# A change to a kernel

A Trainium2 kernel in Tile for eight cores. Each change is traced through the code before it is run; then its result is given, and at the end why.

## The inputs

From the reference program:

~~~python
D_MODEL = 1024
BATCH = 1
SEQ = 256
DEPTH = 2
HEAD_DIM = 64
MOBA_HEADS = 8
MOBA_BLOCK = 256
MOBA_TOPK = 3
SB_HEADS = 8
MLA_HEADS = 8
MLA_Q_LORA = 256
MLA_KV_LORA = 128
MLA_NOPE = 64
MLA_ROPE = 32
MLA_V = 64
MLA_QK = MLA_NOPE + MLA_ROPE
ROPE_THETA = 500000.0
PARTIAL_ROT = HEAD_DIM // 4
Q_BLOCK = 128
D_FF = 2816
N_BRANCH = 3
BRANCH_W = 512
N_SUB = 3
EPS = 1e-6
MOBA_W = MOBA_HEADS * HEAD_DIM
SB_W = SB_HEADS * HEAD_DIM
SPLIT_1 = 3 * MOBA_W
SPLIT_2 = SPLIT_1 + 3 * SB_W
SPLIT_3 = SPLIT_2 + MLA_Q_LORA
SPLIT_4 = SPLIT_3 + MLA_KV_LORA
SPLIT_5 = SPLIT_4 + MLA_ROPE
N_IN = SPLIT_5 + N_BRANCH * D_MODEL
kernel_name = 'hybrid_moba_stickbreak_mla_macaron'
_drawn_inputs = setup_float32
def setup_float32(seed: int = 0) -> dict:
    key = jax.random.key(0)
    ks = jax.random.split(key, 20)
    f32 = jnp.float32
    nrm = lambda k, shape, fan: jax.random.normal(k, shape, f32) * fan ** -0.5
    return {
        'x': jax.random.normal(ks[0], (BATCH, SEQ, D_MODEL), f32),
        'c': jax.random.normal(ks[1], (BATCH, D_MODEL), f32),
        'ada_w': 0.2 * nrm(ks[2], (DEPTH, D_MODEL, N_SUB * 3 * D_MODEL), D_MODEL),
        'ada_b': 0.01 * jax.random.normal(ks[3], (DEPTH, N_SUB * 3 * D_MODEL), f32),
        'norm_pre': 1.0 + 0.05 * jax.random.normal(ks[4], (DEPTH, N_SUB, D_MODEL), f32),
        'norm_post': 1.0 + 0.05 * jax.random.normal(ks[5], (DEPTH, N_SUB, D_MODEL), f32),
        'ffn_w_gate': nrm(ks[6], (DEPTH, 2, D_MODEL, D_FF), D_MODEL),
        'ffn_w_up': nrm(ks[7], (DEPTH, 2, D_MODEL, D_FF), D_MODEL),
        'ffn_w_down': nrm(ks[8], (DEPTH, 2, D_FF, D_MODEL), D_FF),
        'mix_w_in': nrm(ks[9], (DEPTH, D_MODEL, N_IN), D_MODEL),
        'mix_b_gate': 0.1 * jax.random.normal(ks[10], (DEPTH, N_BRANCH, D_MODEL), f32),
        'mla_q_norm': 1.0 + 0.05 * jax.random.normal(ks[11], (DEPTH, MLA_Q_LORA), f32),
        'mla_w_uq': nrm(ks[12], (DEPTH, MLA_Q_LORA, MLA_HEADS * MLA_QK), MLA_Q_LORA),
        'mla_kv_norm': 1.0 + 0.05 * jax.random.normal(ks[13], (DEPTH, MLA_KV_LORA), f32),
        'mla_w_ukv': nrm(ks[14], (DEPTH, MLA_KV_LORA, MLA_HEADS * (MLA_NOPE + MLA_V)), MLA_KV_LORA),
        'mix_w_branch': nrm(ks[15], (DEPTH, N_BRANCH, BRANCH_W, D_MODEL), BRANCH_W),
        'mix_w_out': nrm(ks[16], (DEPTH, D_MODEL, D_MODEL), D_MODEL),
    }
def setup_float32(seed=0):
    import zlib
    import numpy as np
    out = dict(_drawn_inputs(seed))
    spreads = {}
    factors = {'mla_q_norm': 4.768}
    for name, (base, spread) in spreads.items():
        noise = np.random.default_rng([zlib.crc32(name.encode()), seed]).standard_normal(out[name].shape)
        drawn = base * np.exp(spread * noise) if base else spread * noise
        out[name] = __import__('jax').numpy.asarray(drawn.astype(out[name].dtype))
    for name, factor in factors.items():
        out[name] = (out[name] * factor).astype(out[name].dtype)
    return out
def setup_inputs():
    return {k: jnp.asarray(v).astype(jnp.bfloat16) for k, v in setup_float32(0).items()}
~~~

## The kernel

This version passes the check below.

~~~python
import numpy as np
import ml_dtypes
from concourse import mybir
import concourse.bass as bass
from contextlib import ExitStack
BF = mybir.dt.bfloat16
F32 = mybir.dt.float32
I32 = mybir.dt.int32
ALU = mybir.AluOpType
AF = mybir.ActivationFunctionType
AX = mybir.AxisListType
RANKS = ("core_a", "core_b", "hbm")
RG = [list(range(8))]
D = 1024
T = 128
KT = 8
EPS = 1e-6
THETA = 500000.0
GCLAMP = -40.0
NEG = -1e30
WINDOW = 4
def input_shard_spec():
    return {
        "c": (None, RANKS),
        "ada_w": (None, RANKS, None),
        "ffn_w_gate": (None, None, None, RANKS),
        "ffn_w_up": (None, None, None, RANKS),
        "ffn_w_down": (None, None, RANKS, None),
        "mix_b_gate": (None, None, RANKS),
        "mla_w_uq": (None, None, RANKS),
        "mla_w_ukv": (None, None, RANKS),
        "mix_w_branch": (None, None, None, RANKS),
        "mix_w_out": (None, RANKS, None),
    }
def _tables():
    pos = np.arange(256, dtype=np.float32)
    def angles(n):
        inv = np.power(np.float32(THETA), -np.arange(0, n, 2, dtype=np.float32) / np.float32(n))
        return (pos[:, None] * inv[None, :]).astype(np.float32)
    ap, am = angles(16), angles(32)
    cosp = np.concatenate([np.cos(ap), np.cos(ap)], 1).T
    sinp = np.concatenate([-np.sin(ap), np.sin(ap)], 1).T
    cosm = np.concatenate([np.cos(am), np.cos(am)], 1).T
    sinm = np.concatenate([-np.sin(am), np.sin(am)], 1).T
    tab = np.zeros((128, 256), np.float32)
    tab[0:16] = sinp
    tab[32:48] = sinp
    tab[64:96] = cosm
    tab[96:128] = sinm
    return tab, np.ascontiguousarray(cosp.astype(np.float32))
def kernel(tc, ins, outs):
    with tc.manual_schedule():
        _body(tc, ins, outs)
def _body(tc, ins, outs):
    nc = tc.nc
    V, A, P, G, SP = nc.vector, nc.scalar, nc.tensor, nc.gpsimd, nc.sync
    out = outs[0]
    A.preload_act_table_set("natural_log_exp_and_others")
    ii = np.arange(128)
    ident_np = np.eye(128, dtype=np.float32)
    ones_np = np.ones((128, 128), np.float32)
    causal_np = np.where(ii[None, :] <= ii[:, None], 0.0, NEG).astype(np.float32)
    strict_np = np.where(ii[None, :] < ii[:, None], 0.0, NEG).astype(np.float32)
    cst_np = np.concatenate([ident_np, ones_np, causal_np, strict_np], 1).astype(ml_dtypes.bfloat16)
    tab_np, cosp_np = _tables()
    cst_d = nc.inline_tensor(cst_np, name="cst_bf16")
    tab_d = nc.inline_tensor(tab_np, name="rope_tab")
    cosp_d = nc.inline_tensor(cosp_np, name="rope_cosp")
    pid = SP.partition_id()
    with ExitStack() as es:
        one = es.enter_context(tc.tile_pool(name="one", bufs=1))
        wk = es.enter_context(tc.tile_pool(name="wk", bufs=1))
        pp = es.enter_context(tc.tile_pool(name="pp", bufs=8, space=bass.MemoryType.PSUM))
        def ps(shape, dt=F32):
            return pp.tile(shape, dt, name="ps", tag="ps")
        chain = []
        def load(dst, src):
            d = SP.dma_start(out=dst, in_=src)
            chain.append(d)
            if len(chain) > WINDOW:
                tc.add_manual_dep(d.ins, chain[-1 - WINDOW].ins.name,
                                  mybir.DependencyInfo(mybir.DependencyClass.Sync, mybir.DependencyReason.DATA),
                                  reason="bounds the queue that an exchange waits behind")
        c_t = one.tile([128, 1], BF, name="c_t")
        A.dma_start(out=c_t[:], in_=ins["c"][0, :].rearrange("(p o) -> p o", o=1))
        ada = {}
        def load_ada(l, s):
            if s == 0:
                ada[l] = one.tile([128, 9216], BF, name="ada", tag="ada")
            for j in range(s * 4, s * 4 + 4):
                load(ada[l][:, j * 768:(j + 1) * 768], ins["ada_w"][l, :, j * 768:(j + 1) * 768])
        load_ada(0, 0)
        cst = one.tile([128, 4, 128], BF, name="cst")
        A.dma_start(out=cst[:].rearrange("p a b -> p (a b)"), in_=cst_d[:, :])
        ident, ones, causal, strict = (cst[:, i, :] for i in range(4))
        vin = []
        for i in range(2):
            t = one.tile([128, 128], BF, name=f"vin{i}")
            A.dma_start(out=t[0:72, :], in_=ins["ada_b"][i, :].rearrange("(r f) -> r f", f=128))
            src = ins["norm_pre"] if i == 0 else ins["norm_post"]
            A.dma_start(out=t[72:120, :], in_=src[:, :, :].rearrange("l s (k f) -> (l s k) f", f=128))
            vin.append(t)
        A.dma_start(out=vin[0][120:126, :], in_=ins["mix_b_gate"][:, :, :].rearrange("l n f -> (l n) f"))
        A.dma_start(out=vin[1][120:124, :], in_=ins["mla_q_norm"][:, :].rearrange("l (k f) -> (l k) f", f=128))
        A.dma_start(out=vin[1][124:126, :], in_=ins["mla_kv_norm"][:, :])
        xn_in = []
        for h in range(2):
            t = one.tile([128, D], BF, name=f"xin{h}", tag=f"bx{h}")
            load(t[:], ins["x"][0, h * 128:(h + 1) * 128, :])
            xn_in.append(t)
        xo_in = one.tile([32, D], BF, name="xo_in")
        for h in range(2):
            load(xo_in[h * 16:(h + 1) * 16, :], ins["x"][0, bass.ds(pid * 16 + h * 128, 16), :])
        wg, wu, wd = {}, {}, {}
        def load_gu(l, f):
            wg[l, f] = one.tile([128, KT, 352], BF, name="wg", tag=f"wg{(l * 2 + f) % 3}")
            wu[l, f] = one.tile([128, KT, 352], BF, name="wu", tag=f"wu{(l * 2 + f) % 3}")
            for w, nm in ((wg, "ffn_w_gate"), (wu, "ffn_w_up")):
                src = ins[nm][l, f].rearrange("(k p) c -> p k c", p=128)
                for k in range(0, KT, 2):
                    load(w[l, f][:, k:k + 2, :], src[:, k:k + 2, :])
        def load_d(l, f):
            wd[l, f] = one.tile([128, 3, D], BF, name="wd", tag=f"wd{(l * 2 + f) % 3}")
            V.memset(wd[l, f][0:32, 2, :], 0.0)
            for m in range(2):
                load(wd[l, f][:, m, :], ins["ffn_w_down"][l, f, m * 128:(m + 1) * 128, :])
            load(wd[l, f][32:128, 2, :], ins["ffn_w_down"][l, f, 256:352, :])
        wqk, wr, wl, wgt, wb1, wb2, wo, wuq, wukv = ({} for _ in range(9))
        def load_mix(l):
            w_in = ins["mix_w_in"][l].rearrange("(k p) c -> p k c", p=128)
            wuq[l] = one.tile([128, 2, 128], BF, name=f"wuq{l}")
            load(wuq[l][:, :, 0:96], ins["mla_w_uq"][l].rearrange("(k p) c -> p k c", p=128))
            wukv[l] = one.tile([128, 128], BF, name=f"wukv{l}")
            load(wukv[l][:], ins["mla_w_ukv"][l])
            wl[l] = one.tile([128, KT, 416], BF, name=f"wl{l}")
            for k in range(0, KT, 2):
                load(wl[l][:, k:k + 2, :], w_in[:, k:k + 2, 3072:3488])
            wqk[l] = one.tile([128, KT, 3, 2, 64], BF, name=f"wqk{l}")
            for t in range(3):
                for b in range(2):
                    load(wqk[l][:, :, t, b, :], w_in[:, :, bass.ds(pid * 64 + (b * 1536 + t * 512), 64)])
            wgt[l] = one.tile([128, KT, 3, 128], BF, name=f"wgt{l}")
            for n in range(3):
                for k in range(0, KT, 4):
                    load(wgt[l][:, k:k + 4, n, :], w_in[:, k:k + 4, bass.ds(pid * 128 + (3488 + n * 1024), 128)])
            wb1[l] = one.tile([128, 8, 128], BF, name=f"wb1{l}")
            wb2[l] = one.tile([64, 8, 128], BF, name=f"wb2{l}")
            for n in range(2):
                load(wb1[l][n * 64:(n + 1) * 64, :, :], ins["mix_w_branch"][l, n].rearrange("(r p) c -> p r c", p=64))
            load(wb2[l][:], ins["mix_w_branch"][l, 2].rearrange("(r p) c -> p r c", p=64))
            wo[l] = one.tile([128, D], BF, name=f"wo{l}")
            load(wo[l][:], ins["mix_w_out"][l])
        def prep_mix(l):
            wr[l] = one.tile([128, KT, 128], BF, name=f"wr{l}")
            for k in range(2):
                V.tensor_scalar(wuq[l][:, k, 0:96], wuq[l][:, k, 0:96], vec[1][:, 120 + l * 2 + k:121 + l * 2 + k],
                                96.0 ** -0.5, ALU.mult, ALU.mult)
            V.tensor_scalar(wukv[l][:], wukv[l][:], vec[1][:, 124 + l:125 + l], None, ALU.mult)
            V.tensor_copy(wuq[l][:, :, 96:112], wuq[l][:, :, 80:96])
            V.tensor_copy(wuq[l][:, :, 112:128], wuq[l][:, :, 64:80])
            V.tensor_copy(wr[l][:, :, 64:96], wl[l][:, :, 384:416])
            V.tensor_copy(wr[l][:, :, 96:112], wl[l][:, :, 400:416])
            V.tensor_copy(wr[l][:, :, 112:128], wl[l][:, :, 384:400])
            for t in range(2):
                V.memset(wr[l][:, :, t * 32 + 16:t * 32 + 32], 0.0)
                V.tensor_copy(wr[l][:, :, t * 32:t * 32 + 8], wqk[l][:, :, t, 0, 8:16])
                V.tensor_copy(wr[l][:, :, t * 32 + 8:t * 32 + 16], wqk[l][:, :, t, 0, 0:8])
        load_gu(0, 0)
        load_ada(0, 1)
        load_d(0, 0)
        tab = one.tile([128, 256], F32, name="tab")
        load(tab[:], tab_d[:, :])
        cosp = one.tile([16, 256], F32, name="cosp")
        load(cosp[:], cosp_d[:, :])
        load_mix(0)
        load_ada(0, 2)
        load_gu(0, 1)
        load_d(0, 1)
        hrec = [one.tile([128, 8, 128], BF, name=f"hrec{h}") for h in range(2)]
        yrec = [one.tile([128, 8, 128], BF, name=f"yrec{h}") for h in range(2)]
        yg1 = [one.tile([128, 8, T], BF, name=f"yga{h}") for h in range(2)]
        yg2 = [one.tile([64, 8, T], BF, name=f"ygb{h}") for h in range(2)]
        frec = [one.tile([128, D], BF, name=f"frec{h}") for h in range(2)]
        mrec = [one.tile([128, 8, n], F32, name=f"mrec{i}") for i, n in enumerate((24, 24, 24, 72))]
        shared = [t[:] for t in hrec + yrec + yg1 + yg2 + frec + mrec]
        cc = es.enter_context(tc.collective(replica_groups=RG, shared_outs=shared, sems=40))
        sem_i = [0]
        def next_sem():
            sem_i[0] += 1
            return cc.sems[sem_i[0] - 1]
        def send(dst, src, **kw):
            s = next_sem()
            inc = cc.remote_dma_broadcast_einops(dst, src, remote_sem=s, **kw)
            cc.wait_inc(s, inc, acquire=[dst])
        pe = [0.0]
        def mm(o, lhsT, rhs, start=True, stop=True, n=128):
            P.matmul(o, lhsT=lhsT, rhs=rhs, start=start, stop=stop)
            pe[0] += 0.055 if n > 32 else 0.025
        def tr(o, i, idn):
            P.transpose(o, i, idn)
            pe[0] += 0.06
        eps = one.tile([128, 1], F32, name="eps")
        V.memset(eps[:], EPS)
        vec = []
        def sigmoid_exp(dst, src, e):
            A.activation(e, src, AF.Exp, scale=-1.0)
            A.activation(e, e, AF.Ln, bias=1.0)
            A.activation(dst, e, AF.Exp, scale=-1.0)
        cact = one.tile([128, 1], BF, name="cact")
        cc0 = one.tile([128, 1], F32, name="cc0")
        V.tensor_scalar(cc0[:], c_t[:], GCLAMP, None, ALU.max)
        ce = one.tile([128, 1], F32, name="ce")
        csg = one.tile([128, 1], F32, name="csg")
        sigmoid_exp(csg[:], cc0[:], ce[:])
        V.tensor_tensor(cact[:], csg[:], c_t[:], ALU.mult)
        bgate = one.tile([128, 6], F32, name="bgate")
        def vectors():
            for i in range(2):
                pt = ps([128, 128], BF)
                tr(pt[:, 0:126], vin[i][0:126, :], ident[0:126, 0:126])
                t = one.tile([128, 126], F32, name=f"vec{i}")
                V.tensor_copy(t[:], pt[:, 0:126])
                vec.append(t)
            V.tensor_copy(bgate[:], vec[0][:, 120:126])
            for l in range(2):
                for s in (0, 2):
                    o = 72 + (l * 3 + s) * 8
                    V.tensor_scalar(vec[1][:, o:o + 8], vec[1][:, o:o + 8], 0.5, None, ALU.mult)
        mod = [one.tile([128, 72], F32, name=f"mod{l}") for l in range(2)]
        Sx = [one.tile([128, 24], F32, name=f"Sx{l}") for l in range(2)]
        Gx = [one.tile([128, 24], F32, name=f"Gx{l}") for l in range(2)]
        def ada_mm(i, l, j0, j1):
            n = j1 - j0
            pm = ps([128, 512])
            for j in range(n):
                mm(pm[:, j:j + 1], ada[l][:, (j0 + j) * 128:(j0 + j + 1) * 128], cact[:])
            ms = one.tile([128, n], F32, name=f"ms{i}")
            V.tensor_copy(ms[:], pm[:, 0:n])
            send(mrec[i][:], ms[:], repeat="R p f -> S p R f")
        def ada_fin(i, l, j0, j1):
            V.tensor_reduce(mod[l][:, j0:j1], mrec[i][:].rearrange("p r j -> p j r"), AX.X, ALU.add)
            V.tensor_tensor(mod[l][:, j0:j1], mod[l][:, j0:j1], vec[l][:, j0:j1], ALU.add)
            for s in range(j0 // 24, j1 // 24):
                o = 72 + (l * 3 + s) * 8
                V.scalar_tensor_tensor(Sx[l][:, s * 8:s * 8 + 8], mod[l][:, s * 24 + 8:s * 24 + 16], 1.0,
                                       vec[0][:, o:o + 8], ALU.add, ALU.mult)
                V.scalar_tensor_tensor(Gx[l][:, s * 8:s * 8 + 8], mod[l][:, s * 24 + 16:s * 24 + 24], 1.0,
                                       vec[1][:, o:o + 8], ALU.add, ALU.mult)
        def rsqrt(dst, src, scale):
            A.activation(dst, src, AF.Ln, scale=scale, bias=eps[:])
            A.activation(dst, dst, AF.Exp, scale=-0.5)
        x_own = [one.tile([128, KT, 16], F32, name=f"x_own{h}") for h in range(2)]
        h0 = [None, None]
        def first_h():
            ss = wk.tile([128, 2], F32, name="ss0")
            r = wk.tile([128, 2], F32, name="ss1")
            pt = []
            for h in range(2):
                junk = wk.tile([128, D], BF, name="junk", tag=f"ysrc{h}")
                A.activation(junk[:], xn_in[h][:], AF.Square, accum_out=ss[:, h:h + 1])
            rsqrt(r[:], ss[:], 1.0 / D)
            for h in range(2):
                xs = xn_in[h]
                V.tensor_scalar(xs[:], xs[:], r[:, h:h + 1], None, ALU.mult)
                p = [ps([128, 4, 128], BF), ps([128, 4, 128], BF)]
                for k in range(KT):
                    tr(p[k % 2][:, k // 2, :], xs[:, k * 128:(k + 1) * 128], ident)
                pt.append(p)
            po = ps([128, KT, 32], BF)
            for k in range(KT):
                tr(po[:, k, :], xo_in[:, k * 128:(k + 1) * 128], ident[0:32, 0:32])
            for h in range(2):
                V.tensor_copy(x_own[h][:], po[:, :, h * 16:(h + 1) * 16])
            ada_fin(0, 0, 0, 24)
            for h in range(2):
                ht = one.tile([128, KT, T], BF, name=f"h0{h}", tag=f"h0{h}")
                for k in range(KT):
                    sc, sh = Sx[0][:, k:k + 1], mod[0][:, k:k + 1]
                    if k % 2:
                        A.activation(ht[:, k, :], pt[h][1][:, k // 2, :], AF.Identity, bias=sh, scale=sc)
                    else:
                        V.tensor_scalar(ht[:, k, :], pt[h][0][:, k // 2, :], sc, sh, ALU.mult, ALU.add)
                h0[h] = lambda k, ht=ht: ht[:, k, :]
        def send_partial(h, py):
            ysrc = wk.tile([128, 8, KT, 16], BF, name="ysrc", tag=f"ysrc{h}")
            for i in range(2):
                o = ysrc[:, :, i * 4:(i + 1) * 4, :].rearrange("p s k t -> p k s t")
                s = py[i][:].rearrange("p k (s t) -> p k s t", t=16)
                if i:
                    A.activation(o, s, AF.Copy)
                else:
                    V.tensor_copy(o, s)
            send(yrec[h][:], ysrc[:].rearrange("p s k t -> p s (k t)"), rearrange="R p S f -> S p R f")
        def ffn(h, l, f, hk):
            cols = (0, 128, 224)
            gc = wk.tile([128, 3, T], F32, name="gc", tag=f"gc{h}")
            sg = wk.tile([128, 3, T], F32, name="sg", tag=f"sg{h}")
            a = wk.tile([128, 3, T], BF, name="act", tag=f"act{h}")
            for m in range(3):
                pg = ps([128, T])
                for k in range(KT):
                    mm(pg[:], wg[l, f][:, k, cols[m]:cols[m] + 128], hk(k), k == 0, k == KT - 1)
                V.tensor_scalar(gc[:, m, :], pg[:], GCLAMP, None, ALU.max)
                sigmoid_exp(sg[:, m, :], gc[:, m, :], sg[:, m, :])
                yield 0.0
            for m in range(3):
                V.tensor_tensor(sg[:, m, :], gc[:, m, :], sg[:, m, :], ALU.mult)
                pu = ps([128, T])
                for k in range(KT):
                    mm(pu[:], wu[l, f][:, k, cols[m]:cols[m] + 128], hk(k), k == 0, k == KT - 1)
                V.tensor_tensor(a[:, m, :], sg[:, m, :], pu[:], ALU.mult)
                yield 0.0 if m < 2 else 0.5
            py = [ps([128, 4, T]), ps([128, 4, T])]
            for kd in range(KT):
                for m in range(3):
                    mm(py[kd // 4][:, kd % 4, :], wd[l, f][:, m, kd * 128:(kd + 1) * 128], a[:, m, :], m == 0, m == 2)
            send_partial(h, py)
        def sumsq(dst, sq):
            for k in range(KT):
                mm(dst, ones, sq[:, k, :], k == 0, k == KT - 1, n=16)
        def bc_t(vecap):
            return vecap.unsqueeze(2).to_broadcast([128, KT, 16])
        def bc_k(vecap):
            return vecap.unsqueeze(1).to_broadcast([128, KT, 16])
        def norm(h, l, s, last):
            yield 2.7
            py = ps([128, KT, 16])
            for r in range(8):
                mm(py[:].rearrange("p k t -> p (k t)"), ident, yrec[h][:, r, :], r == 0, r == 7)
            sq = wk.tile([128, KT, 16], BF, name="sq", tag=f"sq{h}")
            A.activation(sq[:], py[:], AF.Square)
            yg = wk.tile([128, KT, 16], F32, name="yg", tag=f"yg{h}")
            V.tensor_tensor(yg[:], py[:], bc_t(Gx[l][:, s * 8:s * 8 + 8]), ALU.mult)
            yield 0.5
            pq = ps([128, 16])
            sumsq(pq[:], sq)
            r = wk.tile([128, 16], F32, name="rn", tag=f"rn{h}")
            rsqrt(r[:], pq[:], 1.0 / D)
            V.tensor_tensor(yg[:], yg[:], bc_k(r[:]), ALU.mult)
            x = x_own[h]
            if last:
                xo = wk.tile([128, KT, 16], BF, name="xo", tag=f"sq{h}")
                V.tensor_tensor(xo[:], x[:], yg[:], ALU.add)
                yield 0.9
                pt = ps([16, KT, 128], BF)
                for k in range(KT):
                    tr(pt[:, k, :], xo[:, k, :], ident)
                fs = wk.tile([16, KT, 128], BF, name="fs", tag=f"ysrc{h}")
                V.tensor_copy(fs[:, 0:4, :], pt[:, 0:4, :])
                A.activation(fs[:, 4:8, :], pt[:, 4:8, :], AF.Copy)
                send(frec[h][:], fs[:].rearrange("p k f -> p (k f)"), repeat="R t f -> S (R t) f")
                SP.dma_start(out=out[0, h * 128:(h + 1) * 128, :], in_=frec[h][:])
                return None
            V.tensor_tensor(x[:], x[:], yg[:], ALU.add)
            l2, s2 = (l, s + 1) if s < 2 else (l + 1, 0)
            sq = wk.tile([128, KT, 16], BF, name="sq", tag=f"sq{h}")
            A.activation(sq[:], x[:], AF.Square)
            xs = wk.tile([128, KT, 16], F32, name="xsm", tag=f"xsm{h}")
            V.tensor_tensor(xs[:], x[:], bc_t(Sx[l2][:, s2 * 8:s2 * 8 + 8]), ALU.mult)
            yield 1.7
            pq = ps([128, 16])
            sumsq(pq[:], sq)
            r = wk.tile([128, 16], F32, name="rn", tag=f"rn{h}")
            rsqrt(r[:], pq[:], 1.0 / D)
            V.tensor_tensor(xs[:], xs[:], bc_k(r[:]), ALU.mult)
            hs = wk.tile([128, KT, 16], BF, name="hs", tag=f"hs{h}")
            V.tensor_tensor(hs[:], xs[:], bc_t(mod[l2][:, s2 * 24:s2 * 24 + 8]), ALU.add)
            send(hrec[h][:], hs[:].rearrange("p k t -> p (k t)"), repeat="R p f -> S p R f")
            yield 2.9
            return lambda k: hrec[h][:, :, k * 16:(k + 1) * 16]
        kT, kM, vN, vM = {}, {}, {}, {}
        gth = {}
        def mix1(h, l, hk):
            tok = slice(h * 128, (h + 1) * 128)
            def w1(shape, dt, nm):
                return wk.tile(shape, dt, name=nm, tag=f"{nm}_{h}")
            if h == 0:
                prep_mix(l)
            pk, pl = ps([128, T]), ps([128, 2, T])
            for i, o in ((2, pk[:]), (0, pl[:, 0, :]), (1, pl[:, 1, :])):
                for k in range(KT):
                    mm(o, wl[l][:, k, i * 128:(i + 1) * 128], hk(k), k == 0, k == KT - 1)
                if i == 2:
                    csk = w1([128, T], BF, "csk")
                    A.activation(csk[:], pk[:], AF.Square)
                yield 0.0
            csq = w1([128, 2, T], BF, "csq")
            A.activation(csq[:], pl[:], AF.Square)
            craw = w1([128, 2, T], BF, "craw")
            V.tensor_copy(craw[:], pl[:])
            pn = ps([128, T])
            mm(pn[:], ones, csk[:])
            rkv = w1([128, T], F32, "rkv")
            rsqrt(rkv[:], pn[:], 1.0 / 128)
            ckv = w1([128, T], BF, "ckv")
            V.tensor_tensor(ckv[:], rkv[:], pk[:], ALU.mult)
            pa = ps([128, 2, T])
            qk = w1([128, 2, T], BF, f"qk{l}")
            for t in range(2):
                for k in range(KT):
                    mm(pa[:, t, :], wqk[l][:, k, t, :, :].rearrange("p b c -> p (b c)"), hk(k), k == 0, k == KT - 1)
                yield 0.0
            A.activation(qk[:], pa[:], AF.Copy)
            kT[l, h] = qk
            cs = w1([16, 2, T], F32, "cs")
            V.tensor_tensor(cs[:], pa[0:16, :, :], cosp[:, tok].unsqueeze(1).to_broadcast([16, 2, T]), ALU.mult)
            pq = ps([128, T])
            for i in range(2):
                mm(pq[:], wuq[l][:, i, :], craw[:, i, :], i == 0, i == 1)
            ps1 = ps([128, 1])
            for i in range(2):
                mm(ps1[:], csq[:, i, :], ones[:, 0:1], i == 0, i == 1, n=1)
            rq = w1([128, 1], F32, "rq")
            rsqrt(rq[:], ps1[:], 1.0 / 256)
            qM = w1([96, T], BF, "qM")
            rqt = w1([128, T], F32, "rqt")
            V.tensor_tensor(rqt[64:128, :], pq[64:128, :], tab[64:128, tok], ALU.mult)
            A.activation(qM[0:64, :], pq[0:64, :], AF.Copy)
            V.tensor_tensor(qM[64:96, :], rqt[64:96, :], rqt[96:128, :], ALU.add)
            pr = ps([128, T])
            for k in range(KT):
                mm(pr[:], wr[l][:, k, :], hk(k), k == 0, k == KT - 1)
            pkv = ps([128, 2, T])
            mm(pkv[0:64, 0, :], wukv[l][:, 0:64], ckv[:])
            mm(pkv[:, 1, 0:64], ckv[:], wukv[l][:, 64:128])
            rt = w1([128, T], F32, "rt")
            V.tensor_tensor(rt[:], pr[:], tab[:, tok], ALU.mult)
            kM[l, h] = w1([96, T], BF, "kM")
            A.activation(kM[l, h][0:64, :], pkv[0:64, 0, :], AF.Copy)
            for t in range(2):
                V.tensor_tensor(qk[0:16, t, :], cs[:, t, :], rt[t * 32:t * 32 + 16, :], ALU.add)
            V.tensor_tensor(kM[l, h][64:96, :], rt[64:96, :], rt[96:128, :], ALU.add)
            vM[l, h] = w1([128, 64], BF, "vM")
            V.tensor_copy(vM[l, h][:], pkv[:, 1, 0:64])
            yield 0.0
            pv = ps([128, T])
            for k in range(KT):
                mm(pv[:], wqk[l][:, k, 2, :, :].rearrange("p b c -> p (b c)"), hk(k), k == 0, k == KT - 1)
            vT = w1([128, T], BF, "vT")
            A.activation(vT[:], pv[:], AF.Copy)
            yield 0.0
            while h and (l, 0) not in vN:
                yield 0.1
            nk = h + 1
            nkeys = nk * 128
            def scores(q, kk, msk):
                p = ps([128, 256])
                for j in range(nk):
                    lastj = j == nk - 1
                    mm(p[:, j * 128:(j + 1) * 128], q, kk[j], True, not lastj)
                    if lastj:
                        mm(p[:, j * 128:(j + 1) * 128], ident, msk, False, True)
                return p
            def softmax_a(nm, p, scale):
                mx = w1([128, 1], F32, nm + "mx")
                V.reduce_max(mx[:], p[:, 0:nkeys], AX.X)
                V.tensor_scalar(mx[:], mx[:], scale, -1.0, ALU.mult, ALU.mult)
                e = w1([128, 256], BF, nm + "e")
                sm = w1([128, 1], F32, nm + "sm")
                A.activation(e[:, 0:nkeys], p[:, 0:nkeys], AF.Exp, bias=mx[:], scale=scale, accum_out=sm[:])
                return e, sm
            def softmax_b(nm, e, sm):
                V.reciprocal(sm[:], sm[:])
                V.tensor_scalar(e[:, 0:nkeys], e[:, 0:nkeys], sm[:], None, ALU.mult)
                return e
            pB = scores(qk[64:128, 0, :], [kT[l, j][64:128, 1, :] for j in range(nk)], strict)
            zc = w1([128, 256], F32, "zc")
            V.tensor_scalar(zc[:, 0:nkeys], pB[:, 0:nkeys], -GCLAMP / 0.125, None, ALU.min)
            pA = scores(qk[0:64, 0, :], [kT[l, j][0:64, 1, :] for j in range(nk)], causal)
            A.activation(zc[:, 0:nkeys], zc[:, 0:nkeys], AF.Exp, scale=0.125)
            A.activation(zc[:, 0:nkeys], zc[:, 0:nkeys], AF.Ln, bias=1.0)
            A.activation(zc[:, 0:nkeys], zc[:, 0:nkeys], AF.Exp, scale=-1.0)
            eA, smA = softmax_a("sa", pA, 0.125)
            pt = ps([128, 128], BF)
            tr(pt[:], vT[:], ident)
            pC = scores(qM[0:96, :], [kM[l, j][0:96, :] for j in range(nk)], causal)
            vN[l, h] = w1([128, 128], BF, "vN")
            cp = w1([128, 257], F32, "cp")
            V.memset(cp[:, nkeys:nkeys + 1], 1.0)
            rev = zc[:, 0:nkeys][:, ::-1]
            V.tensor_copy(vN[l, h][:], pt[:])
            eC, smC = softmax_a("sc", pC, rq[:])
            V.tensor_tensor_scan(cp[:, 0:nkeys][:, ::-1], rev, rev, 1.0, ALU.mult, ALU.bypass)
            wB = w1([128, 256], BF, "wB")
            V.tensor_tensor(wB[:, 0:nkeys], cp[:, 1:nkeys + 1], cp[:, 0:nkeys], ALU.subtract)
            wA = softmax_b("sa", eA, smA)
            wC = softmax_b("sc", eC, smC)
            yield 0.0
            gt = wk.tile([128, 3, T], F32, name="gt", tag=f"gt{h}")
            gth[h] = gt
            for n in range(3):
                pg = ps([128, T])
                for k in range(KT):
                    mm(pg[:], wgt[l][:, k, n, :], hk(k), k == 0, k == KT - 1)
                V.tensor_scalar(gt[:, n, :], pg[:], bgate[:, l * 3 + n:l * 3 + n + 1], GCLAMP, ALU.add, ALU.max)
                yield 0.0
            y1, y2 = w1([128, T], BF, "y1"), w1([64, T], BF, "y2")
            br = ((wB, [vN[l, j][:, 64:128] for j in range(nk)], y1[64:128, :]),
                  (wA, [vN[l, j][:, 0:64] for j in range(nk)], y1[0:64, :]),
                  (wC, [vM[l, j][:] for j in range(nk)], y2[:]))
            wt = []
            for i, (w, vs, dst) in enumerate(br):
                pt = ps([128, 2, 128], BF)
                for j in range(nk):
                    tr(pt[:, j, :], w[:, j * 128:(j + 1) * 128], ident)
                t = w1([128, 2, 128], BF, f"wt{i}")
                if i == 1:
                    A.activation(t[:, 0:nk, :], pt[:, 0:nk, :], AF.Copy)
                else:
                    V.tensor_copy(t[:, 0:nk, :], pt[:, 0:nk, :])
                wt.append(t)
            yield 0.2
            for i, (w, vs, dst) in enumerate(br):
                po = ps([128, T])
                po_ = po[64:128, :] if i == 0 else po[0:64, :]
                for j in range(nk):
                    mm(po_, vs[j], wt[i][:, j, :], j == 0, j == nk - 1)
                if i == 1:
                    A.activation(dst, po_, AF.Copy)
                else:
                    V.tensor_copy(dst, po_)
                if i == 1:
                    send(yg1[h][:], y1[:], repeat="R p f -> S p R f")
            send(yg2[h][:], y2[:], repeat="R p f -> S p R f")
            sigmoid_exp(gt[:], gt[:], gt[:])
            yield 2.7
        def mix2(h, l):
            m3 = wk.tile([128, 3, T], F32, name="m3", tag=f"gc{h}")
            gt = gth[h]
            for n in range(3):
                o = ps([128, T])[:]
                for r in range(8):
                    if n < 2:
                        lo = slice(n * 64, (n + 1) * 64)
                        mm(o, wb1[l][lo, r, :], yg1[h][lo, r, :], r == 0, r == 7)
                    else:
                        mm(o, wb2[l][:, r, :], yg2[h][:, r, :], r == 0, r == 7)
                V.tensor_tensor(m3[:, n, :], gt[:, n, :], o, ALU.mult)
                if n == 1:
                    V.tensor_tensor(m3[:, 0, :], m3[:, 0, :], m3[:, 1, :], ALU.add)
                yield 0.0 if n < 2 else 0.8
            mg = wk.tile([128, T], BF, name="mg", tag=f"mg{h}")
            V.tensor_tensor(mg[:], m3[:, 0, :], m3[:, 2, :], ALU.add)
            py = [ps([128, 4, T]), ps([128, 4, T])]
            for kd in range(KT):
                mm(py[kd // 4][:, kd % 4, :], wo[l][:, kd * 128:(kd + 1) * 128], mg[:])
            send_partial(h, py)
        def stream(h):
            hk = h0[h]
            for l in range(2):
                if l:
                    hk = yield from norm(h, 0, 2, False)
                yield from ffn(h, l, 0, hk)
                if l == 0:
                    if h == 0:
                        ada_mm(1, 0, 24, 48)
                        yield 1.0
                    else:
                        ada_fin(1, 0, 24, 48)
                hk = yield from norm(h, l, 0, False)
                if l == 0 and h == 0:
                    ada_mm(2, 0, 48, 72)
                    load_ada(1, 0)
                    load_ada(1, 1)
                    load_ada(1, 2)
                    load_gu(1, 0)
                    load_d(1, 0)
                    load_mix(1)
                    yield 0.7
                yield from mix1(h, l, hk)
                if l == 0 and h == 1:
                    ada_fin(2, 0, 48, 72)
                    load_gu(1, 1)
                    load_d(1, 1)
                yield from mix2(h, l)
                hk = yield from norm(h, l, 1, False)
                yield from ffn(h, l, 1, hk)
                if l == 0:
                    if h == 0:
                        ada_mm(3, 1, 0, 72)
                        yield 0.0
                    else:
                        ada_fin(3, 1, 0, 72)
            yield from norm(h, 1, 2, True)
        vectors()
        ada_mm(0, 0, 0, 24)
        first_h()
        t_pe = 0.0
        run = {0: (0.0, stream(0)), 1: (0.5, stream(1))}
        while run:
            i = min(run, key=lambda j: (max(run[j][0], t_pe), run[j][0], j))
            ready, g = run[i]
            pe[0] = 0.0
            try:
                dt = next(g)
            except StopIteration:
                del run[i]
                continue
            t_pe = max(t_pe, ready) + pe[0]
            run[i] = (t_pe + dt, g)
~~~

## The check

Each version is built for the chip and then run in the instruction-level simulator with its race detector on. The run must end, and the outputs must be finite and agree with the reference within bounds. A version can fail by a data race, a semaphore race, a deadlock, NaN or inf, wrong values, a read of memory that it has not written, or a refusal by the build. The simulator fills memory that was never written with NaN and refuses most reads of bytes that still belong to an earlier tile. Tile gives a tile its slot at its first write; tiles of one tag take their slots in the order in which the code first writes them, while other ready work may be reordered; a deadlock over slots is found when the kernel is built.

## Change 1, to the kernel above

~~~diff
--- before.py
+++ after.py
@@ -18,7 +18,6 @@
 THETA = 500000.0
 GCLAMP = -40.0
 NEG = -1e30
-WINDOW = 4
 def input_shard_spec():
     return {
         "c": (None, RANKS),
@@ -73,12 +72,12 @@
         pp = es.enter_context(tc.tile_pool(name="pp", bufs=8, space=bass.MemoryType.PSUM))
         def ps(shape, dt=F32):
             return pp.tile(shape, dt, name="ps", tag="ps")
-        chain = []
+        chain, window = [], [6]
         def load(dst, src):
             d = SP.dma_start(out=dst, in_=src)
             chain.append(d)
-            if len(chain) > WINDOW:
-                tc.add_manual_dep(d.ins, chain[-1 - WINDOW].ins.name,
+            if len(chain) > window[0]:
+                tc.add_manual_dep(d.ins, chain[-1 - window[0]].ins.name,
                                   mybir.DependencyInfo(mybir.DependencyClass.Sync, mybir.DependencyReason.DATA),
                                   reason="bounds the queue that an exchange waits behind")
         c_t = one.tile([128, 1], BF, name="c_t")
@@ -96,13 +95,13 @@
         vin = []
         for i in range(2):
             t = one.tile([128, 128], BF, name=f"vin{i}")
-            A.dma_start(out=t[0:72, :], in_=ins["ada_b"][i, :].rearrange("(r f) -> r f", f=128))
+            G.dma_start(out=t[0:72, :], in_=ins["ada_b"][i, :].rearrange("(r f) -> r f", f=128))
             src = ins["norm_pre"] if i == 0 else ins["norm_post"]
-            A.dma_start(out=t[72:120, :], in_=src[:, :, :].rearrange("l s (k f) -> (l s k) f", f=128))
+            G.dma_start(out=t[72:120, :], in_=src[:, :, :].rearrange("l s (k f) -> (l s k) f", f=128))
             vin.append(t)
-        A.dma_start(out=vin[0][120:126, :], in_=ins["mix_b_gate"][:, :, :].rearrange("l n f -> (l n) f"))
-        A.dma_start(out=vin[1][120:124, :], in_=ins["mla_q_norm"][:, :].rearrange("l (k f) -> (l k) f", f=128))
-        A.dma_start(out=vin[1][124:126, :], in_=ins["mla_kv_norm"][:, :])
+        G.dma_start(out=vin[0][120:126, :], in_=ins["mix_b_gate"][:, :, :].rearrange("l n f -> (l n) f"))
+        G.dma_start(out=vin[1][120:124, :], in_=ins["mla_q_norm"][:, :].rearrange("l (k f) -> (l k) f", f=128))
+        G.dma_start(out=vin[1][124:126, :], in_=ins["mla_kv_norm"][:, :])
         xn_in = []
         for h in range(2):
             t = one.tile([128, D], BF, name=f"xin{h}", tag=f"bx{h}")
@@ -139,6 +138,7 @@
             for t in range(3):
                 for b in range(2):
                     load(wqk[l][:, :, t, b, :], w_in[:, :, bass.ds(pid * 64 + (b * 1536 + t * 512), 64)])
+            window[0] = 3
             wgt[l] = one.tile([128, KT, 3, 128], BF, name=f"wgt{l}")
             for n in range(3):
                 for k in range(0, KT, 4):
@@ -172,6 +172,7 @@
         load(tab[:], tab_d[:, :])
         cosp = one.tile([16, 256], F32, name="cosp")
         load(cosp[:], cosp_d[:, :])
+        window[0] = 4
         load_mix(0)
         load_ada(0, 2)
         load_gu(0, 1)
@@ -229,6 +230,7 @@
         mod = [one.tile([128, 72], F32, name=f"mod{l}") for l in range(2)]
         Sx = [one.tile([128, 24], F32, name=f"Sx{l}") for l in range(2)]
         Gx = [one.tile([128, 24], F32, name=f"Gx{l}") for l in range(2)]
+        ada_done = set()
         def ada_mm(i, l, j0, j1):
             n = j1 - j0
             pm = ps([128, 512])
@@ -238,6 +240,9 @@
             V.tensor_copy(ms[:], pm[:, 0:n])
             send(mrec[i][:], ms[:], repeat="R p f -> S p R f")
         def ada_fin(i, l, j0, j1):
+            if i in ada_done:
+                return
+            ada_done.add(i)
             V.tensor_reduce(mod[l][:, j0:j1], mrec[i][:].rearrange("p r j -> p j r"), AX.X, ALU.add)
             V.tensor_tensor(mod[l][:, j0:j1], mod[l][:, j0:j1], vec[l][:, j0:j1], ALU.add)
             for s in range(j0 // 24, j1 // 24):
@@ -353,6 +358,12 @@
                 return None
             V.tensor_tensor(x[:], x[:], yg[:], ALU.add)
             l2, s2 = (l, s + 1) if s < 2 else (l + 1, 0)
+            if (l2, s2) == (0, 1):
+                ada_fin(1, 0, 24, 48)
+            elif l2 == 0:
+                ada_fin(2, 0, 48, 72)
+            else:
+                ada_fin(3, 1, 0, 72)
             sq = wk.tile([128, KT, 16], BF, name="sq", tag=f"sq{h}")
             A.activation(sq[:], x[:], AF.Square)
             xs = wk.tile([128, KT, 16], F32, name="xsm", tag=f"xsm{h}")
@@ -555,9 +566,8 @@
                     if h == 0:
                         ada_mm(1, 0, 24, 48)
                         yield 1.0
-                    else:
-                        ada_fin(1, 0, 24, 48)
                 hk = yield from norm(h, l, 0, False)
+                yield from mix1(h, l, hk)
                 if l == 0 and h == 0:
                     ada_mm(2, 0, 48, 72)
                     load_ada(1, 0)
@@ -566,10 +576,8 @@
                     load_gu(1, 0)
                     load_d(1, 0)
                     load_mix(1)
-                    yield 0.7
-                yield from mix1(h, l, hk)
+                    yield 1.4
                 if l == 0 and h == 1:
-                    ada_fin(2, 0, 48, 72)
                     load_gu(1, 1)
                     load_d(1, 1)
                 yield from mix2(h, l)
@@ -579,8 +587,6 @@
                     if h == 0:
                         ada_mm(3, 1, 0, 72)
                         yield 0.0
-                    else:
-                        ada_fin(3, 1, 0, 72)
             yield from norm(h, 1, 2, True)
         vectors()
         ada_mm(0, 0, 0, 24)
@@ -588,7 +594,7 @@
         t_pe = 0.0
         run = {0: (0.0, stream(0)), 1: (0.5, stream(1))}
         while run:
-            i = min(run, key=lambda j: (max(run[j][0], t_pe), run[j][0], j))
+            i = min(run, key=lambda j: (max(run[j][0], t_pe), j))
             ready, g = run[i]
             pe[0] = 0.0
             try:
~~~

### Trace

1. The hunks in order.
 - `WINDOW = 4` goes; `window = [6]` replaces it and `load` reads `window[0]`. This touches SP load DMAs only.
 - The seven `vin` loads (`ada_b`, `norm_pre`, `norm_post`, `mix_b_gate`, `mla_q_norm`, `mla_kv_norm`) go from `A` to `G`.
 - `window[0] = 3` is set inside `load_mix`, and 4 just before `load_mix(0)`.
 - `ada_done` makes `ada_fin` run once per `i`.
 - `norm` calls `ada_fin(1)`, `(2)` or `(3)` by `(l2, s2)`; three calls leave `stream`.
 - `ada_mm(2, ...)` and the layer-1 loads move from before `mix1` to after it, with `yield 1.4`.
 - The picker's tie-break drops `run[j][0]`, so stream 0 wins ties.

2. The window. `chain.append(d)` precedes the test `len(chain) > window[0]`. At 6, the seventh load has length 7 and index -7, which is `chain[0]`. At 4 the index is -5, at 3 it is -4; the chain is longer than that by then. Each target is an earlier load on the same SP queue, so every edge points backwards and no cycle arises. `WINDOW` has no other printed use. The edges only bound the queue; the reader waits come from Tile.

3. `vin` on `G`. The Trainium skill's DMA page restricts transpose to the SP/ACT queues; these are plain bf16-to-bf16 copies from DRAM to SBUF, so the GpSimd queue may issue them. Rows 0:72, 72:120, 120:126 fill `vin[0]`; 0:72, 72:120, 120:124, 124:126 fill `vin[1]`. `tr(pt[:, 0:126], vin[i][0:126, :], ...)` reads only 126 rows, all written. The wait of that transpose belongs to the tile, not to the issuing queue.

4. Does `ada_fin` ever precede its `ada_mm` in trace order? That would read `mrec` before any send. Run the picker by hand. Stream 0 wins ties: six ffn steps of 8 x 0.055 take t_pe to 2.64, ready 3.14. Stream 1 takes two steps, to 3.52. Stream 0 then runs the down matmuls (24 x 0.055 = 1.32) and `ada_mm(1)` (1.32) in one step, to 6.16. Stream 1's tail ends near 9.74. Stream 0 reaches `ada_fin(1, 0, 24, 48)` near 11.1, long after `ada_mm(1)` was traced, and stream 1 finds 1 in `ada_done`. So the send and its `cc.wait_inc(..., acquire=[dst])` precede the reduce.

5. Index 2. `elif l2 == 0` means (0, 2), which comes from `norm(h, 0, 1, False)`. In stream 0, `ada_mm(2, 0, 48, 72)` is traced between `mix1` and `mix2`, ahead of that norm. Could stream 1 get there first? It enters `mix1` with readiness about 18.4 against stream 0's 16.1, loses ties, ends `mix1` with its own `yield 2.7`, then needs `mix2` and a norm yield of 2.7. Stream 0's 2.7 starts earlier, so its step comes first.

6. Index 3. `norm(h, 0, 2, False)` gives l2 = 1, s2 = 0, so `ada_fin(3, 1, 0, 72)`. `ada_mm(3)` sits directly after stream 0's second ffn in the same step as its tail. Later calls for (1, 1) and (1, 2) return early; the last norm returns before the branch.

7. Consumers of the moved results. `Gx[0][:, 8:16]` is read in `norm(h, 0, 1)`, after `ada_fin(1)` in `norm(0, 0, 0)`. `Gx[0][:, 16:24]` is read in `norm(h, 0, 2)`, after `ada_fin(2)`. `Sx[1]` and `mod[1]` are read just below the call of `ada_fin(3)` in the same norm, and `Gx[1]` later. In each norm the call stands above the `xs` line that reads `Sx`. The mixer reads neither. Every read has its writer ahead.

8. The `ada` slot, one buffer. `ada_mm(2)` is still traced before `load_ada(1, 0)`, which first writes the new tile; the slot wait is on matmuls already in PE's order. `load_ada(0, 2)` precedes on SP. For layer 1, (1, 0) uses wg2/wu2/wd2, unused before; (1, 1) uses tag 0, whose readers, both streams' `ffn(h, 0, 0)`, are traced long before. `load_mix(1)` names fresh tiles and precedes `prep_mix(1)` in stream 0.

9. Does the stronger priority of stream 0 break cross-stream tiles? `vN`, `vM`, `kM` have tags per `h` without `l`, so stream 0's layer-1 `mix1` must follow stream 1's layer-0 reads of `vN[0, 0]`. Between the two, stream 0 sits out 2.7 + 1.4 + 0.8 + 2.7 + 0.5 + 1.7 + 2.9 and more, above 12, while `mix1` costs about 6 on PE plus its own 2.9. Stream 1 runs in those gaps, so its reads are traced first. The loop `while h and (l, 0) not in vN` advances by 0.1 and ends. `prep_mix(0)` runs in stream 0's first `mix1` step at 16.1, ahead of stream 1's.

10. PSUM, eight slots on `ps`. Can a suspended stream hold tiles whose reader is traced after a ninth allocation has no slot? Across yields a stream holds `pk` and `pl`, or `pa` alone; scores, gates and outputs are evacuated before yielding. Stream 1 can stop with `pk`, `pl` at stream 0's `yield 0.2`; stream 0 then takes three `po` tiles and yields 2.7. That is five. Later, `pm` and the three `mix2` tiles are each read at once; two `py` follow. A suspended two plus about four live stays under eight, so no slot cycle is formed.

11. Exchanges. Sends: 4 for `ada`, 8 ffn, 4 `mix2`, 10 `hrec`, 8 `yg`, 2 `frec` = 36 against `sems=40`, each with its own semaphore. All cores trace one identical order. `mrec` buffers are each written once. Reuse of `hrec` on a peer still follows that peer's `yrec` send, made after its reads; the per-stream order is unchanged by the moves.

12. V order. `ada_fin(2)` on V in stream 0's norm waits for sends whose V copies `ms` stand earlier in V's order on every core, so no core waits on something behind its own wait. Operands of `ada_fin` are as before: SBUF only, same shapes.

13. Weighing: no fault survived. The riskiest new access is the reduce of `mrec[2]` inside `norm`, closed by `ada_mm(2, 0, 48, 72)` traced before `mix2` in stream 0. Some doubt remains over the slot policy under the new interleaving and the GpSimd queue beside the exchanges. The forecast is a pass.

Verdict before the run: it passes the check (chance of passing: 83 in 100).

### Result

The version passed the check.

## Why change 1 passed

A near version read memory that it had not written, or went out of bounds:

~~~text
concourse.bass_interp.WorkerFailure: Worker process crashed during simulation: 1 (exit code 1), 2 (exit code 1), 3 (exit code 1), 4 (exit code 1), 5 (exit code 1), 6 (exit code 1), 7 (exit code 1), 8 (exit code 1)
Worker 1 raised RuntimeError: Attempt to read data for sbuf tensor Sx1_237 (id: 53) accessed memory that's uninitialized
(The other workers' errors are in this exception's `raised`, and on stderr.)
~~~

From that version to this one:

~~~diff
--- before.py
+++ after.py
@@ -231,4 +231,5 @@
         Sx = [one.tile([128, 24], F32, name=f"Sx{l}") for l in range(2)]
         Gx = [one.tile([128, 24], F32, name=f"Gx{l}") for l in range(2)]
+        ada_done = set()
         def ada_mm(i, l, j0, j1):
             n = j1 - j0
@@ -240,4 +241,7 @@
             send(mrec[i][:], ms[:], repeat="R p f -> S p R f")
         def ada_fin(i, l, j0, j1):
+            if i in ada_done:
+                return
+            ada_done.add(i)
             V.tensor_reduce(mod[l][:, j0:j1], mrec[i][:].rearrange("p r j -> p j r"), AX.X, ALU.add)
             V.tensor_tensor(mod[l][:, j0:j1], mod[l][:, j0:j1], vec[l][:, j0:j1], ALU.add)
@@ -355,4 +359,10 @@
             V.tensor_tensor(x[:], x[:], yg[:], ALU.add)
             l2, s2 = (l, s + 1) if s < 2 else (l + 1, 0)
+            if (l2, s2) == (0, 1):
+                ada_fin(1, 0, 24, 48)
+            elif l2 == 0:
+                ada_fin(2, 0, 48, 72)
+            else:
+                ada_fin(3, 1, 0, 72)
             sq = wk.tile([128, KT, 16], BF, name="sq", tag=f"sq{h}")
             A.activation(sq[:], x[:], AF.Square)
@@ -557,6 +567,4 @@
                         ada_mm(1, 0, 24, 48)
                         yield 1.0
-                    else:
-                        ada_fin(1, 0, 24, 48)
                 hk = yield from norm(h, l, 0, False)
                 yield from mix1(h, l, hk)
@@ -571,5 +579,4 @@
                     yield 1.4
                 if l == 0 and h == 1:
-                    ada_fin(2, 0, 48, 72)
                     load_gu(1, 1)
                     load_d(1, 1)
@@ -581,6 +588,4 @@
                         ada_mm(3, 1, 0, 72)
                         yield 0.0
-                    else:
-                        ada_fin(3, 1, 0, 72)
             yield from norm(h, 1, 2, True)
         vectors()
~~~

The easiest place to break is the first read of layer 1's modulation. `norm(0, 0, 2, False)` has l2 = 1, s2 = 0 and reads `Sx[1]` in the `xs` line. Only `ada_fin(3, 1, 0, 72)` writes `Sx[1]`.

In the near version that call stood in the `else` arm of `stream`, run by stream 1 alone after its second ffn. Nothing printed there made stream 0's norm wait for stream 1's generator. Stream 1 traces the call before its own norm, so the early reader must be stream 0, traced first. Tile can only order a read after a write already traced. The message fits: `Sx1_237` "accessed memory that's uninitialized".

Here `norm` itself calls `ada_fin(3, 1, 0, 72)` above the `xs` line. Whichever stream arrives first traces the writes, and `ada_done` drops the repeats. That order comes from the code and holds for any interleaving.

What still depends on the picker, for i = 1, 2 and 3, is that `ada_mm(i, ...)`, in stream 0 only, is traced before stream 1 can call `ada_fin(i, ...)`; stream 0's own call follows it in the code. Stream 0 runs ahead: `ada_mm(1)` is traced in the step starting at 3.52, and the first `ada_fin(1)` at about 11.1. After that, `acquire=[dst]` in `send` makes the reduce of `mrec[i]` wait for the count. The pass shows the simulator only; a chip was not run.

The trace in hindsight. The forecast was right. Step 7 decided it: "the call stands above the `xs` line that reads `Sx`", which is what the near version lacked. Steps 4 and 5 support it; recounting gives the same 2.64, 3.52, 6.16 and 9.74, the 18.4 against 16.1, and in step 11 the 36 sends. Step 6 gives where `ada_mm(3)` sits but no times for stream 1's arrival, so that order for index 3 was left thinner than for 1 and 2. Step 13 picked `mrec[2]` as riskiest, while the near run shows `Sx[1]`, index 3, as the place that broke. The pass settles step 13's doubts about the slots and the GpSimd queue for this build and simulator run.

To carry over. When a change reorders generators that share tiles, check for each shared tile that the writing call is traced before the first read in whichever stream gets there first, since Tile orders a read only after writes already traced.
